# A change to a kernel

A Trainium2 kernel in Tile. Each change is traced through the code before it is run; then its result is given, and at the end why.

## The inputs

From the reference program:

~~~python
D_MODEL = 1024
BATCH = 1
SEQ = 1024
DEPTH = 1
GRID_W = 64
CTX_LEN = 256
FOURIER_WIDTH = D_MODEL // 2
FOURIER_GROUPS = 4
FOURIER_GROUP_DIM = FOURIER_WIDTH // FOURIER_GROUPS
LRU_WIDTH = D_MODEL
LRU_HEADS = 8
LRU_HEAD_DIM = LRU_WIDTH // LRU_HEADS
LRU_CONV_W = 4
LRU_C = 8.0
N_DIR = 2
D_FF = 2816
N_MOD = 6
RMS_EPS = 1e-6
IN_WIDTH = FOURIER_WIDTH + 2 * LRU_WIDTH + 2 * D_MODEL
kernel_name = "fourier_rglru_convffn_hybrid_dit"
_drawn_inputs = setup_inputs
def setup_inputs(seed: int = 0) -> dict:
    key = jax.random.key(seed)
    ks = jax.random.split(key, 24)
    f32 = jnp.float32
    L, D, R, F = DEPTH, D_MODEL, LRU_WIDTH, FOURIER_WIDTH
    def nrm(k, shape, scale):
        return jax.random.normal(k, shape, f32) * scale
    a_target = jax.random.uniform(ks[12], (L, N_DIR, R), f32, 0.9, 0.999)
    sig = a_target ** (1.0 / LRU_C)
    lru_lambda = jnp.log(sig) - jnp.log1p(-sig)
    return {
        "x": nrm(ks[0], (BATCH, SEQ, D), 1.0),
        "c": nrm(ks[1], (BATCH, D), 1.0),
        "ctx": nrm(ks[2], (BATCH, CTX_LEN, D), 1.0),
        "c_ctx": nrm(ks[3], (D,), 1.0),
        "mod_w": nrm(ks[4], (L, D, N_MOD * D), 0.5 * D ** -0.5),
        "mod_b": nrm(ks[5], (L, N_MOD * D), 0.02),
        "norm1_g": 1.0 + nrm(ks[6], (L, D), 0.02),
        "norm2_g": 1.0 + nrm(ks[7], (L, D), 0.02),
        "w_in": nrm(ks[8], (L, D, IN_WIDTH), D ** -0.5),
        "lru_conv_w": nrm(ks[9], (L, LRU_CONV_W, R), LRU_CONV_W ** -0.5),
        "lru_conv_b": nrm(ks[10], (L, R), 0.02),
        "lru_ga_w": nrm(ks[11], (L, N_DIR, LRU_HEADS, LRU_HEAD_DIM, LRU_HEAD_DIM), LRU_HEAD_DIM ** -0.5),
        "lru_ga_b": nrm(ks[13], (L, N_DIR, R), 0.02),
        "lru_gx_w": nrm(ks[14], (L, N_DIR, LRU_HEADS, LRU_HEAD_DIM, LRU_HEAD_DIM), LRU_HEAD_DIM ** -0.5),
        "lru_gx_b": nrm(ks[15], (L, N_DIR, R), 0.02),
        "lru_lambda": lru_lambda,
        "w_fourier": nrm(ks[16], (L, F, D), F ** -0.5),
        "w_lru_out": nrm(ks[17], (L, R, D), R ** -0.5),
        "w_o": nrm(ks[18], (L, D, D), D ** -0.5),
        "ffn_w_up": nrm(ks[19], (L, D, 2 * D_FF), D ** -0.5),
        "ffn_conv_w": nrm(ks[20], (L, 3, 3, 2 * D_FF), 1.0 / 3.0),
        "ffn_conv_b": nrm(ks[21], (L, 2 * D_FF), 0.02),
        "ffn_w_down": nrm(ks[22], (L, D_FF, D), D_FF ** -0.5),
        "final_g": 1.0 + nrm(ks[23], (D,), 0.02),
    }
def setup_inputs(seed=0):
    import zlib
    import numpy as np
    out = dict(_drawn_inputs(seed))
    spreads = {}
    factors = {'ctx': 2.944,
     'norm1_g': 6.526,
     'norm2_g': 8.0,
     'lru_ga_b': 8.0,
     'lru_gx_b': 8.0,
     'ffn_conv_b': 8.0,
     'final_g': 2.915}
    for name, (base, spread) in spreads.items():
        noise = np.random.default_rng([zlib.crc32(name.encode()), seed]).standard_normal(out[name].shape)
        drawn = base * np.exp(spread * noise) if base else spread * noise
        out[name] = __import__('jax').numpy.asarray(drawn.astype(out[name].dtype))
    for name, factor in factors.items():
        out[name] = (out[name] * factor).astype(out[name].dtype)
    return out
~~~

## The kernel

This version passes the check below. Parts that the changes do not touch are left out, as marked.

~~~python
import math
from collections import deque
import numpy as np
import concourse.bass as bass
from concourse import mybir
F32 = mybir.dt.float32
F32R = mybir.dt.float32r
AF = mybir.ActivationFunctionType
OP = mybir.AluOpType
S, D, C = 1024, 1024, 256
KT = D // 128
GH, GW = 16, 64
FF = 2816
NP = FF // 128
# ... lines 15 to 19 left out
class Slots:
    def __init__(self, tc, pool):
        self.tc, self.pool = tc, pool
        self.wide = tc.alloc_tile_pool(name="wide", bufs=1)
        self.f4 = deque(f"a{i}" for i in range(N4))
        self.f5 = deque(f"b{i}" for i in range(N5))
# ... lines 26 to 29 left out
    def narrow(self):
# ... lines 31 to 33 left out
        self.f5 = deque(f"c{i}" for i in range(N4B))
# ... lines 35 to 60 left out
class Weight:
    def __init__(self, k, load, shape, scale=None, hi="act", lo="dve"):
        self.k, self._load, self.shape, self.scale = k, load, shape, scale
# ... lines 64 to 68 left out
    def prep(self):
        if self.scale is not None:
            self.k.nc.gpsimd.tensor_tensor(self.raw, self.raw, self.scale(), op=OP.mult)
# ... lines 72 to 82 left out
class K:
    def __init__(self, tc, pools, a):
        self.tc, self.nc = tc, tc.nc
        self.cp, self.sp, self.gp, self.dp = pools
# ... lines 87 to 90 left out
        self.U = {}
        self.q = []
        self.nl = self.np = self.ns = self.nu = 0
        self.jobs = deque((q, k) for q in (3, 4, 2, 5) for k in range(KT))
        self.loaded, self.ended = deque(), deque()
    def copy(self, eng, out, in_):
        if eng == "act":
            self.nc.scalar.activation(out, in_, AF.Copy)
        elif eng == "dve":
# ... lines 100 to 108 left out
    def ahead(self, nl, ns, reserve=0):
        room = self.sl.room_all if self.any_ else self.sl.room
        q = self.q
        while True:
# ... lines 113 to 115 left out
            elif self.nl < len(q) and self.nl < self.nu + nl and \
# ... lines 117 to 152 left out
    def setup(self):
# ... lines 154 to 179 left out
        fcw = a["ffn_conv_w"][0].rearrange("i j (r p) -> (i j r) p", p=128)
        blocks += [[("fcw", fcw[i * 99:(i + 1) * 99], 99)] for i in range(4)]
# ... lines 182 to 184 left out
        for bi, b in enumerate(blocks):
# ... lines 186 to 192 left out
            elif bi == 2:
                self.rest = self.cp.tile([128, 512], F32, name="rest")
                at = n
                col = self.rest[:, 0:n]
            else:
                col = self.rest[:, at:at + n]
# ... lines 199 to 201 left out
            for name, ap, r in b:
                if name == "fcw":
                    self.par.setdefault("fcw", []).append(col)
# ... lines 205 to 215 left out
        ps = self.sm()
# ... lines 217 to 219 left out
    def par_rest(self):
        ps = self.sm()
# ... lines 222 to 226 left out
        self.copy("act", self.rest[:, 0:o], ps[:, 0:o])
    def fcw(self, tap, tile):
        r = tap * 44 + tile
        return self.par["fcw"][r // 99][:, r % 99:r % 99 + 1]
# ... lines 231 to 239 left out
    def softplus(self):
# ... lines 241 to 248 left out
        nc.scalar.activation(e, e, AF.Exp, scale=-1.0)
# ... lines 250 to 268 left out
    def mod(self, depth=3):
        nc, sl = self.nc, self.sl
        if self.loaded:
            q, k, t = self.loaded.popleft()
            col = self.s[:, k, 0:1]
            if k == 0:
                self.acc = t
                nc.vector.tensor_scalar(t, t, col, None, op0=OP.mult)
            else:
                nc.vector.scalar_tensor_tensor(self.acc, t, col, self.acc, op0=OP.mult, op1=OP.add)
                sl.free(t)
            if k == KT - 1:
                if q == 2:
                    self.g1row = self.mod_row(q)
                elif q == 5:
                    self.g2row = self.mod_row(q)
                self.ended.append([q, self.acc, 19])
# ... lines 286 to 290 left out
    def mod_finish(self):
# ... lines 292 to 295 left out
        q, acc, n = self.ended[0]
        wide = q in (2, 5)
        if n == 6 and wide:
            self.parts = [self.sl.get([128, 1024], F32R, any_=True) for _ in range(2)]
            self.copy("act", self.parts[0], acc)
            self.sub("dve", self.parts[1], acc, self.parts[0].bitcast(F32))
        if n in (0, -9):
            (self.mod_bcast if wide else self.mod_sums)(q, self.parts if wide else acc, int(n < 0))
        if n == -9:
            self.ended.popleft()
            self.sl.free(acc, *(self.parts if wide else ()))
# ... lines 307 to 313 left out
    def mod_mm(self, ts):
        ps = self.sm()
# ... lines 316 to 321 left out
        row = self.gp.tile([128, 512], F32, name="rowbuf", tag="rb")
# ... lines 323 to 341 left out
    def mod_bcast(self, q, acc, h):
        nc = self.nc
        row = self.g1row if q == 2 else self.g2row
        e = slice(h * 512, h * 512 + 512)
        ps = self.sm()
        for i, x in enumerate(acc):
            nc.tensor.matmul(ps, self.ones, x[:, e], start=not i, stop=bool(i))
        nc.vector.tensor_tensor(row[:, e], ps, row[:, e], op=OP.add)
    def mod_sums(self, q, acc, h):
# ... lines 351 to 354 left out
        ps = self.sm()
        for i in range(4):
            o = (4 * h + i) * 128
            nc.tensor.transpose(ps[:, i * 128:(i + 1) * 128], acc[:, o:o + 128], self.ident)
# ... lines 359 to 367 left out
    def rstd(self, ss):
# ... lines 369 to 374 left out
        nc.scalar.activation(t, ss, AF.Sqrt, bias=self.eps, scale=1.0 / D)
        def rest():
# ... lines 377 to 388 left out
        return rest
    def start(self):
# ... lines 391 to 412 left out
        def scaled(ts, t0, r=None):
            r = (r or self.rstd(ss[:, t0:t0 + len(ts)]))()
            for i, x in enumerate(ts):
                if i == 3:
                    nc.scalar.activation(x, x, AF.Copy, scale=r[:, i:i + 1])
# ... lines 418 to 451 left out
        def norm(k, al, be):
            hi, lo = sl.get([128, S], F32R), sl.get([128, S], F32R)
            f = sl.get([128, S], any_=True)
            nc.scalar.activation(hi, xT[k], AF.Identity, bias=be, scale=al)
# ... lines 456 to 542 left out
        ps = self.big()
# ... lines 544 to 556 left out
    def w_gate(self, j):
        nc, a = self.nc, self.a
        kk = self
        class G:
            small = True
            def load(s):
                s.raw = kk.gp.tile([128, 4, 128], F32, name="graw", tag="graw")
                nc.sync.dma_start(s.raw[:, 0:2, :], a["lru_ga_w"][0, :, j].rearrange("d p f -> p d f"))
                nc.sync.dma_start(s.raw[:, 2:4, :], a["lru_gx_w"][0, :, j].rearrange("d p f -> p d f"))
            def split(s):
                s.hi = kk.gp.tile([128, 4, 128], F32R, name="ghi", tag="ghi")
                s.lo = kk.gp.tile([128, 4, 128], F32R, name="glo", tag="glo")
# ... lines 569 to 575 left out
    def w_rows(self, ap, k, scale, lo="pool"):
        nc = self.nc
        w = Weight(self, lambda t: nc.sync.dma_start(t, ap[k * 128:(k + 1) * 128, :]), [128, 1024],
                   scale=scale, hi="act", lo=lo)
# ... lines 580 to 587 left out
        q.append(self.w_cols(win, GR, hi="act", lo="pool"))
        q.append(self.w_cols(win, LX, hi="dve", lo="pool"))
# ... lines 590 to 604 left out
    def proj(self, w, ps, chunks=(0, 1), ks=range(KT)):
# ... lines 606 to 626 left out
    def conv1(self, j, u, z, n):
# ... lines 628 to 630 left out
        nc.scalar.activation(u, z, AF.Identity, bias=self.par["cb"][:, j:j + 1], scale=tap[2])
# ... lines 632 to 640 left out
    def gates(self, j, U):
        nc, sl = self.nc, self.sl
        w = self.use(reserve=1)
        u, uh, ul = U
# ... lines 645 to 673 left out
        sl.free(*U)
        return out
    def decay(self, j, RI, U):
        nc, sl = self.nc, self.sl
        c = [slice(d * 8 + j, d * 8 + j + 1) for d in range(2)]
        ta = []
        for d in range(2):
            t = sl.get([128, C + S], big=True)
            nc.scalar.activation(t, RI[d][0], AF.Tanh, scale=self.c4[:, c[d]])
            ta.append(t)
        for d in range(2):
            nc.scalar.activation(RI[d][0], RI[d][0], AF.Exp, scale=self.cm8[:, c[d]])
        U = self.usplit(U) if U is not None else None
# ... lines 687 to 698 left out
        return ta, U
    def zy(self, j):
        w = self.use(reserve=1)
        ps = self.big()
# ... lines 703 to 706 left out
    def lru(self):
        nc, sl = self.nc, self.sl
        self.p = []
        u, ps = self.zx(0)
        self.conv1(0, u[:, C:], ps, S)
        U = self.usplit(u)
        for j in range(8):
# ... lines 714 to 719 left out
            RI = self.gates(j, U)
# ... lines 721 to 727 left out
            (hf, hb), U = self.decay(j, RI, u)
# ... lines 729 to 768 left out
    def fold(self, k):
# ... lines 770 to 775 left out
        e = self.gp.tile([128, H + 2], F32, name="fe", tag="ghi")
        o = self.gp.tile([128, H], F32, name="fo", tag="glo")
# ... lines 778 to 793 left out
        self.U[k] = hi, lo
        yield
    def fourier(self):
# ... lines 797 to 800 left out
        tc_ = self.gp.tile([128, 128], F32, name="tc_", tag="graw")
# ... lines 802 to 813 left out
        def w_load(k):
            wraw[k] = self.gp.tile([128, 4, 128], F32, name="wraw", tag="rb")
# ... lines 816 to 829 left out
        def project(k, U):
            hi, lo = U
# ... lines 832 to 834 left out
            for n in range(4):
                ev, od = bank[n][:, :, 0:66], bank[n][:, :, 64:128]
                e, o = slice(n * 128, n * 128 + 128), slice(H + n * 128, H + n * 128 + 128)
                calls += [(od, hi[:, o], oh, first, False), (od, hi[:, o], ol, False, False),
                          *([(ev[:, :, c], hi[:, e], eh[:, :, c], False, False) for c in (slice(0, 64), slice(64, 66))]
# ... lines 840 to 845 left out
            sl.free(*U)
        sf = []
        def gate(j, between=(), nl=3, ns=2, reserve=0):
# ... lines 849 to 861 left out
        self.U = {}
# ... lines 863 to 875 left out
        def evacuate():
            nonlocal vn, alt
            sl.free(*wk)
            vm.extend(self.gp.tile([2, 348], F32R, name="vm", tag=t) for t in ("ghi", "glo"))
            for x in vm:
                nc.gpsimd.memset(x[:, 252:].bitcast(F32), 0.0)
            alt = self.gp.tile([2, 258], F32R, name="alt", tag="rb")
# ... lines 883 to 919 left out
        for j in range(1, 5):
            k = 2 * j - 2
            project(k, self.U.pop(k))
            at = []
            if j < 4:
                at += [*((i, self.mod) for i in (4, 13, 22, 31, 40)),
                       (0, lambda: step(k + 2, k + 3)), (9, lambda: transform(k + 2)), (8, lambda: step(k + 2)),
                       (23, lambda: project(k + 1, self.U.pop(k + 1))), (24, lambda: step(k + 3)),
# ... lines 928 to 930 left out
            else:
                at += [(11, lambda: project(k + 1, self.U.pop(k + 1))), (11, evacuate), (1, lambda: self.mod(2)), (6, lambda: self.mod(2))]
            gate(j, at, *(((3, 2), (3, 2), (2, 2), (2, 1))[j - 1]))
        COLS = (0, 258), (258, 514), (514, 770), (770, 1026)
        def position(ps, i, m, lhs, mids=None):
            c = slice(*COLS[i])
# ... lines 937 to 939 left out
            for x in mids or ():
                nc.tensor.matmul(ps, x, alt, start=False, stop=x is mids[-1])
# ... lines 942 to 967 left out
        def single():
# ... lines 969 to 975 left out
            b = slice(32, 64)
# ... lines 977 to 991 left out
        def weights(c):
            b = slice(0, 126)
# ... lines 994 to 1005 left out
            for x in (r, e):
# ... lines 1007 to 1011 left out
                if x is r:
# ... lines 1013 to 1016 left out
        def weights_n():
# ... lines 1018 to 1021 left out
            b = slice(64, 96)
# ... lines 1023 to 1025 left out
        def release(k):
# ... lines 1027 to 1029 left out
            elif k == 2:
                weights_n()
            elif k in (3, 5):
# ... lines 1033 to 1036 left out
        def fmm(j, od, ea, eb):
            (eh, el), (oh, ol) = wf[j // 4]
            o = slice(j % 4 * 128, j % 4 * 128 + 128)
            p = slice(0, 126)
            A, B = slice(0, Q), slice(Q, H + 2)
# ... lines 1042 to 1046 left out
            n = slice(j * 128, j * 128 + 128)
# ... lines 1048 to 1052 left out
        def merge(j, ps, pb):
            od, ea, eb = ps[:, 0:H], ps[:, H:H + Q], pb
            f = sl.get([128, S], any_=True)
            e = self.gp.tile([128, H], F32, name="even", tag=("ghi", "glo")[j % 2])
# ... lines 1057 to 1064 left out
            def rest():
# ... lines 1066 to 1074 left out
            return rest
        rest = None
        self.ws = []
        self.ahead(3, 1)
        for j in range(8):
# ... lines 1080 to 1085 left out
            last, rest = rest, merge(j, ps, pb)
            if last is not None:
# ... lines 1088 to 1098 left out
        rest()
    def omm(self, t, ps, ks=range(KT)):
# ... lines 1101 to 1106 left out
    def out_proj(self):
# ... lines 1108 to 1112 left out
        self.x1 = [self.dp.tile([128, 1024], F32, name=f"x1_{t}") for t in range(8)]
# ... lines 1114 to 1123 left out
        def post(t, ps):
# ... lines 1125 to 1129 left out
            def rest():
                nc.vector.tensor_scalar(n, x[t], r(), None, op0=OP.mult)
                nc.sync.dma_start(self.x1[t], x[t])
                sl.free(x[t])
            return rest
# ... lines 1135 to 1138 left out
        def split(name, k, f, eng, hi=None):
            h, l = [self.B[name][i][k // 2][:, k % 2, :] for i in range(2)]
            if hi is None:
# ... lines 1142 to 1149 left out
        def turn0(k):
# ... lines 1151 to 1161 left out
            split("B21" if k > 3 else "B11", kp, f, "dve",
                  lambda h: nc.scalar.activation(h, ps, AF.Identity, bias=sh, scale=sc))
# ... lines 1164 to 1171 left out
        def scale1(kp, bank):
            st[kp] = sl.get([128, 2, 512], any_=True)
            for i, k in enumerate((kp, kp + 4)):
                nc.scalar.activation(st[kp][:, i], bank[:, i * 512:i * 512 + 512], AF.Identity,
                                     bias=self.sh2[:, k:k + 1], scale=self.a2[:, k:k + 1])
        def sums1(kp):
            f12, f22 = st[kp][:, 0], st[kp][:, 1]
            f11, f21 = f0[kp][:, 0], f0[kp][:, 1]
            t2 = self.gp.tile([128, 512], F32, name="t2", tag=("graw", "rb")[kp % 2])
# ... lines 1181 to 1201 left out
        rest = []
# ... lines 1203 to 1206 left out
        for t in range(8):
# ... lines 1208 to 1215 left out
            for i, f in enumerate(mm):
                f()
                if i == (5 if t < 3 else 17) and rest:
                    rest.pop()()
# ... lines 1220 to 1228 left out
            rest.append(post(t, ps))
            if t == 7:
                sl.free(self.g1row)
                rest.pop()()
# ... lines 1233 to 1241 left out
        banks = [self.U[n]["v"] for n in range(2)]
# ... lines 1243 to 1246 left out
        scale1(0, banks[0])
        scale1(1, banks[1])
        self.up_product(1, 0)
        low = sums1(0)
        turn1(2, banks[0])
        scale1(2, banks[0])
        for kp in range(1, 4):
            low2 = sums1(kp)
            low()
            low = low2
            if kp == 1:
                turn1(3, banks[1])
                scale1(3, banks[1])
                self.up_product(1, 2)
        low()
        for n in range(2):
            self.up_touch(n, "v0")
    PRODUCTS = (("A11", "B11", "a0"), ("S2", "T2", "a1"), ("A12", "B21", "a0"), ("S1", "T1", "v1"),
                ("S4", "B22", "a1"), ("S3", "T3", "v0"), ("A22", "T4", "v0"))
    def up_load(self, n):
        sl, w = self.sl, self.a["ffn_w_up_b"]
        u = self.U[n] = {"w": {}}
        for name, b in (("rg", n), ("rv", NP + n)):
            u[name] = sl.get([128, 1024], any_=True)
            self.nc.sync.dma_start(u[name], w[b])
    def up_sums(self, n, which=(0, 1, 2)):
        p, u = self.nc.gpsimd, self.U[n]
        L, R = slice(0, 512), slice(512, 1024)
        rg, rv = u["rg"], u["rv"]
        if 0 in which:
            u["x"] = self.sl.get([128, 1024], any_=True)
            p.tensor_tensor(u["x"][:, L], rg[:, L], rv[:, L], op=OP.subtract)
        if 1 in which:
            p.tensor_tensor(rv[:, L], rv[:, L], rv[:, R], op=OP.add)
        if 2 in which:
            p.tensor_tensor(u["x"][:, R], rv[:, R], u["x"][:, L], op=OP.subtract)
    def up_split(self, n, i):
        sl, u = self.sl, self.U[n]
        L, R = slice(0, 512), slice(512, 1024)
        name = self.PRODUCTS[i][0]
        t, e = {"A11": ("rg", L), "S1": ("rv", L), "S2": ("x", R), "A12": ("rg", R), "S3": ("x", L), "S4": ("rg", R),
                "A22": ("rv", R)}[name]
        src = u[t][:, e]
        w = u["w"][name] = sl.get([128, 2, 512], F32R, any_=True)
        self.copy("act", w[:, 0], src)
        self.sub("pool", w[:, 1], src, w[:, 0].bitcast(F32))
        if name == "A12":
            self.nc.gpsimd.tensor_tensor(src, src, u["x"][:, R], op=OP.subtract)
        if i == 5:
            sl.free(u["x"])
        if i == 4:
            sl.free(u["rg"])
        if i in (3, 6):
            u["both"] = u.get("both", 0) + 1
            if u["both"] == 2:
                sl.free(u["rv"])
    def up_banks(self, n):
        u = self.U[n]
        u["g"], u["v"] = [self.pp.tile([128, 1024], F32, name=x, tag="up", bufs=4) for x in ("ug", "uv")]
    def bank(self, n, b):
        t = self.U[n]["g" if b[0] == "a" else "v"]
        return t[:, 512:] if b[1] == "1" else t[:, 0:512]
    def up_touch(self, n, b):
        x = self.B["B11"][0][0][:, 0, :]
        self.nc.tensor.matmul(self.bank(n, b), x[:, 0:128], x, start=True, stop=True)
    def up_product(self, n, i):
        nc, u = self.nc, self.U[n]
        name, form, b = self.PRODUCTS[i]
        w, (bh, bl) = u["w"].pop(name), self.B[form]
        o = self.bank(n, b)
        fresh = i in (0, 3)
        for k in range(4):
            hi, lo = [w[:, j, k * 128:(k + 1) * 128] for j in range(2)]
            h, l = [x[k // 2][:, k % 2, :] for x in (bh, bl)]
            for m, (x, y) in enumerate(((hi, h), (hi, l), (lo, h))):
                first = fresh and k == 0 and m == 0
                nc.tensor.matmul(o, x, y, start=first, stop=k == 3 and m == 2, skip_group_check=not fresh)
        self.sl.free(w)
        if i == 0:
            self.copy("act", self.bank(n, "a1"), o)
# ... lines 1327 to 1350 stand in the diff
                    continue
# ... lines 1352 to 1360 stand in the diff
    def glu(self, n):
        nc, u = self.nc, self.U[n]
        nc.gpsimd.tensor_tensor(u["ga"], u["ga"], u["va"], op=OP.mult)
        self.sl.free(u["va"])
        nc.sync.dma_start(self.G[n], u["ga"])
        self.sl.free(u["ga"])
        del self.U[n]
    def taps(self, n, x, count):
        t = self.U[n][x]
        for _ in range(min(count, len(t))):
            t.popleft()()
    def ffn(self):
        sl = self.sl
        self.G = [self.dp.tile([128, 1024], F32, name=f"G{n}") for n in range(NP)]
        last = NP - 1
        todo = deque([(0, 4), (0, 5), (0, 6), (1, 1), (1, 3), (1, 4), (1, 5), (1, 6)])
        self.down_plan()
        for n in range(NP):
            if n > 1:
                self.up_banks(n)
            if n + 2 < NP and n:
                self.up_load(n + 2)
            for m, i in [(n, 0), (n - 1, 6)] + [(n, i) for i in range(1, 6)]:
                if m >= 0 and not (n < 2 and i in (0, 2)):
                    if n == 0 or n == 1 and todo:
                        for _ in range(2 if n == 0 else 1):
                            if todo:
                                self.up_split(*todo.popleft())
                    self.up_product(m, i)
                    if m == last:
                        self.up_free(i)
                if n == 0:
                    if i == 3:
                        self.up_load(2)
                    if i == 4:
                        self.up_join(0, "g")
                        self.up_conv(0, "g")
                    continue
                if n + 1 < NP:
                    if n == 1 and i == 0:
                        self.up_sums(2)
                    self.up_split(n + 1, i)
                if n + 2 < NP and i in (3, 4, 5):
                    self.up_sums(n + 2, [i - 3])
                if i == 0:
# ... lines 1406 to 1413 stand in the diff
                    self.gelu(n - 1)
                    self.up_join(n, "g")
                    self.up_conv(n, "g")
                    self.taps(n - 1, "vt", 8)
            if n < last:
                self.up_join(n, "v")
        self.down()
    def up_free(self, i):
        for x in self.B[self.PRODUCTS[i][1]]:
            self.sl.free(*x)
        n = (2, 6, 4, 8, 8, 9, 9)[i]
        self.down_until(self.down_load, n)
        if i in (4, 5):
            for f in (self.down_hi, self.down_lo):
                self.down_until(f, i - 2)
    DOWN = (1, 2, 6, 7, 5, 4, 3)
    def down_plan(self):
        self.st, self.wd, self.ge, self.t2, self.ready, self.halves = {}, {}, {}, {}, {}, {}
        self.spare = None
        self.S2 = [self.dp.tile([128, 512], F32, name=f"S2_{i}") for i in range(11)]
        self.steps = [(p, i) for p in self.DOWN for i in range(11)]
        self.at = dict.fromkeys((self.down_load, self.down_sums, self.down_hi, self.down_lo), 0)
    def half(self):
        if self.spare is None:
            t = self.sl.get([128, 2, 512], any_=True)
            self.spare = t
            return t[:, 0], t
        t, self.spare = self.spare, None
        return t[:, 1], t
    def free_half(self, h):
        t = h[1]
        self.halves[id(t)] = self.halves.get(id(t), 0) + 1
        if self.halves[id(t)] == 2:
            del self.halves[id(t)]
            self.sl.free(t)
    def down_until(self, f, s):
        while self.at[f] < min(s, len(self.steps)):
            f(self.at[f], *self.steps[self.at[f]])
            self.at[f] += 1
    def down_weight(self, i, odd):
        w = self.wd[i, odd] = self.sl.get([128, 1024], any_=True)
        k = 2 * i + odd
        self.nc.sync.dma_start(w, self.a["ffn_w_down"][0][k * 128:(k + 1) * 128, :])
    def down_load(self, s, p, i):
        q = self.nc.sync
        L, R = slice(0, 512), slice(512, 1024)
        if p == 1:
            if (i, 0) not in self.wd:
                self.down_weight(i, 0)
            self.ge[i] = self.sl.get([128, 1024], any_=True)
            q.dma_start(self.ge[i], self.G[2 * i])
        elif p == 2:
            self.down_weight(i, 1)
        if p in (2, 6, 5, 4):
            self.st[s] = self.half()
            q.dma_start(self.st[s][0], self.G[2 * i + 1][:, L if p == 2 else R])
        elif p == 3:
            t = self.st[s] = self.sl.get([128, 1024], any_=True)
            q.dma_start(t[:, L], self.G[2 * i + 1][:, L])
            q.dma_start(t[:, R], self.S2[i])
    def down_sums(self, s, p, i):
        v = self.nc.vector
        L, R = slice(0, 512), slice(512, 1024)
        e, o, g = self.wd.get((i, 0)), self.wd.get((i, 1)), self.ge.get(i)
        if p == 2:
            v.tensor_tensor(g[:, L], g[:, L], g[:, R], op=OP.subtract)
            v.tensor_tensor(e[:, L], e[:, R], e[:, L], op=OP.subtract)
        elif p == 6:
            x = self.st[s][0]
            v.tensor_tensor(x, x, g[:, L], op=OP.subtract)
            self.nc.sync.dma_start(self.S2[i], x)
            t = self.t2[i] = self.half()
            v.tensor_tensor(t[0], o[:, R], e[:, L], op=OP.subtract)
            v.tensor_tensor(o[:, L], o[:, L], t[0], op=OP.subtract)
        elif p == 7:
            v.tensor_tensor(e[:, R], o[:, R], e[:, R], op=OP.subtract)
        elif p == 5:
            h = self.st.pop(s)
            v.tensor_tensor(g[:, R], g[:, R], h[0], op=OP.add)
            self.free_half(h)
        elif p == 3:
            x = self.st[s]
            v.tensor_tensor(x[:, L], x[:, L], x[:, R], op=OP.subtract)
    def factors(self, s, p, i):
        L, R = slice(0, 512), slice(512, 1024)
# ... lines 1499 to 1517 left out
    def down(self):
        nc, sl, a = self.nc, self.sl, self.a
        v, g = nc.vector, nc.gpsimd
        last = NP - 1
        H = slice(0, 512), slice(512, 1024)
# ... lines 1523 to 1525 left out
        tags = ("ghi", "graw", "glo", "rb")
        tasks = deque()
        c11 = [None] * 4
        u = w = p5 = fg = None
        def temp(j):
            return self.gp.tile([128, 512], F32, name="r", tag=tags[j])
        def fetch(t):
            y[t] = sl.get([128, 1024], any_=True)
            nc.sync.dma_start(y[t], self.x1[t])
# ... lines 1535 to 1556 left out
        for p in self.DOWN:
# ... lines 1558 to 1560 left out
            for i in range(11):
                if p == 1:
# ... lines 1563 to 1567 left out
                    if i == 2:
                        self.glu(last - 1)
                    if i < 9:
                        self.taps(last, "gt" if i < 4 else "vt", 2 if i < 8 else 8)
                    if i == 5:
                        self.gelu(last)
                    if i == 9:
                        self.glu(last)
# ... lines 1576 to 1607 left out
            elif p == 6:
# ... lines 1609 to 1614 left out
            elif p == 7:
# ... lines 1616 to 1623 left out
            elif p == 5:
# ... lines 1625 to 1643 left out
            elif p == 4:
# ... lines 1645 to 1670 left out
def build(tc, a):
    with tc.tile_pool(name="const", bufs=1) as cp, tc.tile_pool(name="slots", bufs=1) as sp, \
            tc.tile_pool(name="gate", bufs=1) as gp, \
            tc.tile_pool(name="scratch", bufs=1, space=bass.MemoryType.DRAM) as dp, tc.manual_schedule():
        k = K(tc, (cp, sp, gp, dp), a)
# ... lines 1676 to 1729 left out
~~~

## The check

Each version is built for the chip and then run in the instruction-level simulator with its race detector on. The run must end, and the outputs must be finite and agree with the reference within bounds. A version can fail by a data race, a semaphore race, a deadlock, NaN or inf, wrong values, a read of memory that it has not written, or a refusal by the build. The simulator fills memory that was never written with NaN and refuses most reads of bytes that still belong to an earlier tile. Tile gives a tile its slot at its first write; tiles of one tag take their slots in the order in which the code first writes them, while other ready work may be reordered; a deadlock over slots is found when the kernel is built.

## Change 1, to the kernel above

~~~diff
--- before.py
+++ after.py
@@ -1327,24 +1327,24 @@
         elif i == 1:
             self.copy("act", self.bank(n, "v0"), o)
         elif i == 3:
-            u["p5"] = self.gp.tile([128, 512], F32, name="p5", tag=("ghi", "graw")[n % 2])
+            u["p5"] = self.gp.tile([128, 512], F32, name="p5", tag="ghi")
             self.copy("act", u["p5"], o)
         elif i == 5:
-            u["u3"] = self.gp.tile([128, 512], F32, name="u3", tag=("glo", "rb")[n % 2])
+            u["u3"] = self.gp.tile([128, 512], F32, name="u3", tag="glo")
             self.copy("act", u["u3"], o)
     def up_join(self, n, x):
         o, p = (self.bank(n, "a1"), self.U[n]["p5"]) if x == "g" else (self.bank(n, "v1"), self.U[n]["u3"])
         self.nc.vector.tensor_tensor(o, o, p, op=OP.add)
     def up_conv(self, n, x):
         u = self.U[n]
-        u[x + "a"], u[x + "t"] = self.conv(u[x], n if x == "g" else NP + n)
-    def conv(self, ps, ti):
+        u[x + "a"], u[x + "t"], u[x + "r"] = self.conv(u[x], n if x == "g" else NP + n, x == "v" and n < NP - 1)
+    def conv(self, ps, ti, shared=False):
         nc = self.nc
         acc = self.sl.get([128, S], any_=True)
         nc.scalar.activation(acc, ps, AF.Identity, bias=self.par["fcb"][:, ti:ti + 1], scale=self.fcw(4, ti))
         a3 = acc.rearrange("p (y x) -> p y x", y=GH)
         p3 = ps.rearrange("p (y x) -> p y x", y=GH)
-        taps = deque()
+        taps, rest = deque(), None
         for dy in (-1, 0, 1):
             for dx in (-1, 0, 1):
                 if dy == 0 and dx == 0:
@@ -1352,9 +1352,18 @@
                 y0, y1, x0, x1 = max(0, -dy), GH - max(0, dy), max(0, -dx), GW - max(0, dx)
                 o = a3[:, y0:y1, x0:x1]
                 i = p3[:, y0 + dy:y1 + dy, x0 + dx:x1 + dx]
+                if shared and rest is None:
+                    rest = []
+                    h = (y1 - y0 + 1) // 2
+                    for tag, e in (("graw", slice(0, h)), ("rb", slice(h, y1 - y0))):
+                        m = self.gp.tile([128, 512], F32, name="m", tag=tag)
+                        m = m[:, 0:(min(e.stop, y1 - y0) - e.start) * (x1 - x0)].rearrange("p (y x) -> p y x", x=x1 - x0)
+                        nc.scalar.activation(m, i[:, e], AF.Copy, scale=self.fcw((dy + 1) * 3 + dx + 1, ti))
+                        rest.append((o[:, e], m))
+                    continue
                 taps.append(lambda o=o, i=i, w=self.fcw((dy + 1) * 3 + dx + 1, ti):
                             nc.vector.scalar_tensor_tensor(o, i, w, o, op0=OP.mult, op1=OP.add))
-        return acc, taps
+        return acc, taps, rest
     def gelu(self, n):
         g = self.U[n]["ga"]
         self.nc.scalar.activation(g, g, AF.Gelu_apprx_tanh)
@@ -1406,8 +1415,11 @@
                     self.taps(n - 1, "gt", 8)
                 elif i == 6:
                     self.up_conv(n - 1, "v")
-                elif i == 2 and n > 1:
-                    self.glu(n - 2)
+                elif i == 2:
+                    for o, m in self.U[n - 1]["vr"]:
+                        self.nc.gpsimd.tensor_tensor(o, o, m, op=OP.add)
+                    if n > 1:
+                        self.glu(n - 2)
                 elif i == 3:
                     self.taps(n - 1, "vt", 5)
                 elif i == 4:
~~~

### Trace

1. The diff in order.
 - `up_product`: `p5` always takes tag `ghi` and `u3` always `glo`; before, they alternated with `graw` and `rb`. The pool is `gate`, bufs=1, shape [128,512] F32.
 - `up_conv`: stores a third value under `x + "r"` and passes `shared`, true for "v" with n < 21.
 - `conv`: when shared, the first non-centre tap goes through ACT into two `m` tiles (tags `graw`, `rb`) and is kept in `rest`, not in `taps`.
 - `conv` return: three values.
 - `ffn`, i == 2: GpSimd adds each `m` into the accumulator of n-1, now also for n = 1; `glu(n - 2)` stays under n > 1.

2. Do the single-tag `p5` tiles collide? The product order for one n is (n,0), (n-1,6), (n,1)…(n,5). `p5(n)` is written by `self.copy("act", u["p5"], o)` in product 3. It is read by `up_join(n, "g")` at i == 4 of the same n; n = 0 has its own branch `if i == 4: self.up_join(0, "g")`. `p5(1)` is written at i == 3 of n = 1, after that read in code order. For n = 11 the last reader of `p5(10)` lies a whole trip back, and for n = 21 the join at i == 4 still runs inside `ffn`. Each new first write therefore waits on a read already issued, and the slot never has two live owners.

3. And `u3`? It is written in product 5 of n and read by `if n < last: self.up_join(n, "v")` at the end of the same trip. `u3(1)` comes after the join of `u3(0)`, and `u3(21)` after the join of `u3(20)`. The join of `u3(21)` falls in `down`, on lines left out. There `temp(j)` also uses `tags = ("ghi", "graw", "glo", "rb")`. Could a temp claim `glo` before that join? The printed lines drain "vt" of the last pair from i = 4 of p == 1, so its `up_conv` comes before that, and the join must feed it. The first printed sign of temps belongs to results of a completed p. The exact lines are left out; nothing printed puts a temp ahead of the join.

4. Shapes of `m`. The first pair met is dy = -1, dx = -1: y0 = 1, y1 = 16, x0 = 1, x1 = 64, so 15 rows of 63. `h = (15 + 1) // 2 = 8`. The slices are 0:8 and 8:15. The first tile uses 8·63 = 504 columns, the second 7·63 = 441, both at most 512. `.rearrange("p (y x) -> p y x", x=63)` gives [128,8,63] and [128,7,63]. `o[:, e]` covers rows 1..8 and 9..15, columns 1..63; `i[:, e]` covers rows 0..7 and 8..14, columns 0..62. Shapes match on all sides, and the unwritten tail of `m` is never read.

5. Is the tap the right one? The weight index is `(dy + 1) * 3 + dx + 1` = 0, the same as the removed lambda would use, with the same `ti`. `continue` skips the append, so this tap is applied once; the other seven are queued. `rest is None` is false afterwards, so only one tap goes this way. Only the order of fp32 adds changes.

6. Operand legality. ACT reads PSUM `i[:, e]`: rows 0..7 are the first 512 floats, one 2 KiB bank, and rows 8..14 lie in the second. It writes SBUF fp32 with a [128,1] `scale`; `activation(x, x, AF.Copy, scale=r[:, i:i+1])` has the same operand form. GpSimd then adds `o` and `m`, both in SBUF: `acc` comes from `sl.get`, `m` from `gp`. The Trainium skill's PSUM page bars GpSimd from PSUM; neither operand is there. All start at partition 0.

7. Is "vr" there before its first read? Trip n = 1: i == 0 runs "gt" taps, i == 6 runs `up_conv(0, "v")` and sets `U[0]["vr"]`, then i == 1, then i == 2 reads it. The skip `n < 2 and i in (0, 2)` bars only the product, not the chain below. Trip n = 11: i == 6 sets `U[10]["vr"]`, i == 2 reads it. Trip n = 21: `up_conv(20, "v")` has 20 < 21, so a list is stored and iterated. `up_conv(21, "v")` gives None, with eight taps queued; "vt" is drained by 2 for i = 4..7, making 8, and nobody printed reads its "vr". `glu(n - 2)` deletes `U[n - 2]`, not n-1, and runs after the add.

8. Does the accumulator get all adds before use? `acc` is written by the ACT Identity, then GpSimd adds at i == 2, then DVE `taps(n - 1, "vt", 5)` at i == 3 and the remaining two at i == 4 under `min(count, len(t))`. Consumer `glu(n - 1)` runs at i == 2 of trip n+1. For n = 21, `self.glu(last - 1)` sits in `down`. ACT, GpSimd and DVE touch overlapping bytes of one tile, so Tile derives the semaphores from its access history. GpSimd and DVE adds on the same region are serialised, in code order.

9. `m` slots. `m` of trip n is first written at i == 6 and last read at i == 2 of the same trip. Trip n+1 writes again later, so bufs=1 suffices. Was `graw` or `rb` still owned when the first `m` is written? `p5` and `u3` no longer use them. `t2` in `sums1` and the earlier `rowbuf`, `wraw`, `alt` come before `ffn` in code order. The last `m` is added at i == 2 of trip 21, before `down` calls `temp`. `t2` is [128,512], so the slot need not grow.

10. A wait cycle? ACT waits for GpSimd's add of the previous trip before rewriting `m`. That add stands in GpSimd's queue behind `up_split` subtractions and `up_sums`, which depend on earlier ACT copies and loads only. GpSimd's new add depends on ACT at i == 6, already issued. DVE taps at i == 3 depend on that add. No edge points to a later instruction.

11. PSUM. The new ACT reads are of `u["v"]`, after `up_join(n-1, "v")` and product (n-1, 6). They follow the Identity on the same queue, and DVE taps read the same banks later. The skill's PSUM page makes even two readers on one bank and quadrant collide; Tile serialises same-bank pairs of two engines within a tensor, which covers ACT against DVE and PE here. The `up` slot is released after all accessors, now including these reads.

12. Forecast: every suspicion examined closed. The riskiest new access is GpSimd's read-modify-write of `acc` between ACT and DVE, closed by its place at i == 2 after `up_conv(n - 1, "v")` and ahead of `taps(n - 1, "vt", 5)`. The residual risk is `u3` of the last pair holding `glo` into unprinted lines of `down`. A pass is expected.

Verdict before the run: it passes the check (chance of passing: 88 in 100).

### Result

The version passed the check. It also gave the right result on a Trainium2 chip.

## Why change 1 passed

A near version deadlocked:

~~~text
DeadlockException: Deadlock detected!
Tile m_6080 (needed by I-6081, InstActivation from kernel.py::1361) is waiting for a slot of tag 'graw' of pool 'gate' (bufs=1); all of that tag's slots are held by m_5944.
If the tiles on a line above must be live at the same time, raise bufs= for their tag or give some of them another tag.
  line 1738, in kernel: with _tile.TileContext(nc) as tc:
~~~

From that version to this one:

~~~diff
--- before.py
+++ after.py
@@ -1370,7 +1370,4 @@
     def glu(self, n):
         nc, u = self.nc, self.U[n]
-        if u["vr"] is not None:
-            for o, m in u["vr"]:
-                nc.gpsimd.tensor_tensor(o, o, m, op=OP.add)
         nc.gpsimd.tensor_tensor(u["ga"], u["ga"], u["va"], op=OP.mult)
         self.sl.free(u["va"])
@@ -1419,6 +1416,9 @@
                 elif i == 6:
                     self.up_conv(n - 1, "v")
-                elif i == 2 and n > 1:
-                    self.glu(n - 2)
+                elif i == 2:
+                    for o, m in self.U[n - 1]["vr"]:
+                        self.nc.gpsimd.tensor_tensor(o, o, m, op=OP.add)
+                    if n > 1:
+                        self.glu(n - 2)
                 elif i == 3:
                     self.taps(n - 1, "vt", 5)
~~~

The likeliest break is the lifetime of the `m` tiles. Tags `graw` and `rb` in pool `gate` have one slot each, and `conv` writes a fresh pair at i == 6 of every trip from n = 1 on. Products run in the order 0, 6, 1, 2 and so on, so `m` of pair n-1 is written before i == 2 of trip n. In this version `for o, m in self.U[n - 1]["vr"]:` reads it at that i == 2, so the slot is free again before the next trip's `up_conv(n - 1, "v")`.

The near version kept the adds inside `glu`, which is called as `self.glu(n - 2)`. In trip 2, `up_conv(1, "v")` at i == 6 then needs `graw`, while the tile of pair 0 is still to be read by `glu(0)` at i == 2, later in the same trip. The message names this shape: `m_6080` waits for a slot of `graw`, "bufs=1", held by `m_5944`. That these are the tiles of pairs 1 and 0 is likely; the ids do not say so. The rule comes from the message and the description of the check: a slot is taken at first write, in code order, and a deadlock is found at build. Moving the add earlier also puts it ahead of `self.taps(n - 1, "vt", 5)`.

The trace in hindsight. Step 9 decided it: `m` is written at i == 6 and last read at i == 2 of the same trip, which is the lifetime the near version broke.

Step 5 is false in "Only the order of fp32 adds changes": tap 0 headed the old queue and is still added first, so the order stays and the engines change.

Step 10 is false in listing the add behind splits and sums that "depend on earlier ACT copies and loads only": the previous trip's `glu` multiply also stands ahead from trip 3 on, and it needs DVE taps and the ACT gelu. The conclusion holds, since those are earlier.

Step 3 rested on left-out lines of `down`; the pass settles its `glo` doubt for the build.

To carry over. When a step of a software-pipelined loop is moved to another engine through single-slot scratch tiles, check that the last read of each tile comes, in code order, before the next trip's first write of its tag.
